# A change to a kernel

A Trainium2 kernel in Tile for eight cores. Each change is traced through the code before it is run; then its result is given, and at the end why.

## The inputs

From the reference program:

~~~python
D_MODEL = 1024
BATCH = 1
SEQ = 512
DEPTH = 2
GRID_W = 64
CTX_LEN = 256
D_MIX = D_MODEL
N_GROUPS_MIX = 4
GROUP_W = D_MIX // N_GROUPS_MIX
D_FF = 4 * D_MODEL
NORM_EPS = 1e-6
GN_EPS = 1e-5
CONV_K = 31
CONV_NORM_GROUPS = 4
RW_HEAD = 64
RW_HEADS = GROUP_W // RW_HEAD
RW_DECAY_LORA = 64
RW_A_LORA = 64
RW_GATE_LORA = 128
RW_LNX_EPS = 64e-5
POOL_WINDOWS = (2, 4, 8, 16)
POOL_CH = GROUP_W // len(POOL_WINDOWS)
MLA_HEADS = 4
MLA_NOPE = 64
MLA_ROPE = 32
MLA_V = 64
MLA_Q_RANK = 256
MLA_KV_RANK = 128
ROPE_BASE = 10000.0
Q_BLOCK = 128
N_CONV_IN = 2 * GROUP_W
N_POOL_IN = GROUP_W
N_Q_IN = MLA_Q_RANK
N_RW_IN = 3 * GROUP_W + RW_GATE_LORA + 2 * RW_DECAY_LORA + 2 * RW_A_LORA
N_KV_IN = MLA_KV_RANK + MLA_ROPE
OFF_POOL = N_CONV_IN
OFF_Q = OFF_POOL + N_POOL_IN
OFF_RW = OFF_Q + N_Q_IN
OFF_KV = OFF_RW + N_RW_IN
P_IN = OFF_KV + N_KV_IN
RW_R = 0
RW_K = GROUP_W
RW_V = 2 * GROUP_W
RW_G = 3 * GROUP_W
RW_W = RW_G + RW_GATE_LORA
RW_A = RW_W + 2 * RW_DECAY_LORA
~~~

The reference program's inputs, by name, type and shape, before any split over the cores:

~~~text
x: bfloat16 [1, 512, 1024]
c: bfloat16 [1, 1024]
ctx: bfloat16 [1, 256, 1024]
c_ctx: bfloat16 [1024]
ada_w: bfloat16 [2, 1024, 6144]
ada_b: bfloat16 [2, 6144]
norm1_g: bfloat16 [2, 1024]
norm2_g: bfloat16 [2, 1024]
w_in: bfloat16 [2, 1024, 2336]
w_out: bfloat16 [2, 1024, 1024]
conv_dw: bfloat16 [2, 31, 256]
conv_db: bfloat16 [2, 256]
conv_gn_g: bfloat16 [2, 256]
conv_gn_b: bfloat16 [2, 256]
conv_pw: bfloat16 [2, 256, 256]
pool_w: bfloat16 [2, 4, 64, 64]
pool_scale: bfloat16 [2, 256]
rw_mu_prev: bfloat16 [2, 1152]
rw_mu_next: bfloat16 [2, 1152]
rw_w0: bfloat16 [2, 2, 256]
rw_w2: bfloat16 [2, 2, 64, 256]
rw_a0: bfloat16 [2, 2, 256]
rw_a2: bfloat16 [2, 2, 64, 256]
rw_g2: bfloat16 [2, 128, 256]
rw_kk: bfloat16 [2, 256]
rw_ka: bfloat16 [2, 256]
rw_rk: bfloat16 [2, 4, 64]
rw_lnx_g: bfloat16 [2, 256]
rw_lnx_b: bfloat16 [2, 256]
mla_qn_g: bfloat16 [2, 256]
mla_wuq: bfloat16 [2, 256, 384]
mla_kvn_g: bfloat16 [2, 128]
mla_wukv: bfloat16 [2, 128, 512]
mlp_w1: bfloat16 [2, 1024, 4096]
mlp_w2: bfloat16 [2, 4096, 1024]
final_g: bfloat16 [1024]
~~~

## The kernel

This version passes the check below. Parts that the changes do not touch are left out, as marked.

~~~python
import numpy as np
import ml_dtypes
import concourse.bass as bass
from concourse import mybir
F = mybir.ActivationFunctionType
A = mybir.AluOpType
AX = mybir.AxisListType
BF = mybir.dt.bfloat16
F32 = mybir.dt.float32
G8 = [list(range(8))]
ALL8 = ("core_a", "core_b", "hbm")
HD = ("core_a", "core_b")
# ... lines 13 to 27 left out
        "rw_rk": (None, HD, None),
    }
# ... lines 30 to 36 stand in the diff
        bef = (idx[:, None] < idx[None, :]) if d == 0 else (idx[:, None] > idx[None, :])
        bef = bef.astype(np.float32)
        inc = bef + np.eye(64, dtype=np.float32)
        bd = (idx[:, None] // 8 == idx[None, :] // 8).astype(np.float32)
# ... lines 41 to 53 left out
        inv = np.zeros((128, 2, 96))
        for g, w in enumerate((2, 4, 8, 16)):
            for n, base, off in ((512, 64 * c, 0), (256, 32 * c, 64)):
                tt = base + np.arange(64 if n == 512 else 32)
# ... lines 58 to 64 stand in the diff
    shp = list(a.shape)
    shp[axis] = n
    return a.broadcast_to(shp)
def kernel(tc, ins, outs):
    nc = tc.nc
    V, S, P, T, DQ = nc.vector, nc.scalar, nc.gpsimd, nc.tensor, nc.sync
    cbn, cfn = host_tables()
    pid = nc.partition_id()
    cb_d = nc.inline_tensor(cbn, "cb_tab")
    cf_d = nc.inline_tensor(cfn, "cf_tab")
    id_d = nc.inline_tensor(np.eye(128, dtype=ml_dtypes.bfloat16), "id_tab")
    idf_d = nc.inline_tensor(np.eye(128, dtype=np.float32), "idf_tab")
    QS = [slice(0, 64), slice(64, 128)]
    SYNC = mybir.DependencyInfo(mybir.DependencyClass.Sync, mybir.DependencyReason.DATA)
# ... lines 79 to 91 stand in the diff
            return T.transpose(out, in_, ident)
        def act(out, in_, f, **k):
            return S.activation(out, in_, f, **k)
        def tt(out, a, b, op, eng=None):
            return (eng or V).tensor_tensor(out=out, in0=a, in1=b, op=op)
        def ts(out, a, s1, s2, op0, op1=A.bypass, eng=None):
            return (eng or V).tensor_scalar(out, a, s1, s2, op0, op1)
        def stt(out, a, s, b, op0, op1):
            return V.scalar_tensor_tensor(out=out, in0=a, scalar=s, in1=b, op0=op0, op1=op1)
        def exchange(pairs):
            with tc.collective(replica_groups=G8, shared_outs=[o for o, _, _ in pairs], sems=1) as cc:
                (recv,) = cc.sems
                inc = 0
                for o, i, k in pairs:
                    inc += cc.remote_dma_broadcast_einops(o, i, remote_sem=recv, **k)
                cc.wait_inc(recv, inc, acquire=[o for o, _, _ in pairs])
        cin = st("cin", [16, 128])
# ... lines 109 to 132 stand in the diff
        mUR = cb[:, 256:384]
        mINC = cb[:, 320:384]
# ... lines 135 to 144 stand in the diff
        ones_r = st("ones_r", [1, 128])
        V.memset(ones_r[:], 1.0)
        ones_f = st("ones_f", [96, 128], F32)
# ... lines 148 to 161 stand in the diff
        act(sth[:], p0[:, 0:16], F.Tanh, scale=0.5)
        sraw = st("sraw", [128, 16], F32)
        stt(sraw[:], sth[:], 1.0, p0[:, 0:16], A.add, A.mult)
# ... lines 165 to 181 stand in the diff
            Rh = st("prow_hd", [8, 64])
            P.dma_start(out=Rm[0:2, :], in_=ins["rw_mu_prev"][:, :])
            P.dma_start(out=Rm[2:4, :], in_=ins["rw_mu_next"][:, :])
            for j, ap in enumerate((ins["rw_kk"][:, :], ins["rw_ka"][:, :], ins["rw_a0"][:, 0], ins["rw_rk"][:, 0])):
# ... lines 186 to 215 left out
            par = st("par", [128, 2, 85], F32)
# ... lines 217 to 222 left out
        def conv_diags(l, eng):
            cvd = st("cvd", [128, 62, 64])
            for j in range(0, 62, 16):
                n = min(16, 62 - j)
                tt(cvd[:, j:j + n, :], bc(I2, 1, n), bc(pars[:, l, j:j + n], 2, 64), A.mult, eng=eng)
            return cvd
# ... lines 229 to 257 stand in the diff
            later(dep, W["pw"][:], ins["conv_pw"][l].rearrange("(k p) c -> p k c", p=128))
        def load_out(l, W, dep):
            W["out"] = st("w_out", [128, 8, 1024])
            wo = ins["w_out"][l].rearrange("(k p) c -> p k c", p=128)
            for k in range(0, 8, 2):
                later(dep, W["out"][:, k:k + 2, :], wo[:, k:k + 2, :])
        def load_mlp(l, W, dep):
            W["w1"] = st("w1", [128, 8, 512])
            w1 = ins["mlp_w1"][l].rearrange("(k p) c -> p k c", p=128)
            W["w2"] = st("w2", [128, 4, 1024])
            w2 = ins["mlp_w2"][l].rearrange("(k p) c -> p k c", p=128)
            for k in range(2):
                later(dep, W["w1"][:, 4 * k:4 * k + 4, :], w1[:, 4 * k:4 * k + 4, :])
            for k in range(2):
                later(dep, W["w2"][:, 2 * k:2 * k + 2, :], w2[:, 2 * k:2 * k + 2, :])
        def ada(l):
# ... lines 274 to 287 left out
            m6 = mod[:].rearrange("p r m s -> p (r m) s").rearrange("p (j k) s -> p j k s", k=8)
            gm = st(f"gm{l}", [128, 2, 8, 2], F32)
# ... lines 290 to 292 left out
        def rms_rep(n, pool=pa):
            sq = st("sq", [128, 8, 96])
# ... lines 295 to 302 left out
            dg = st("dg", [96, 96], F32)
            ts(dg[0:n, 0:n], identf[0:n, 0:n], r[0:n], None, A.mult)
            p2 = pool()
            mm(p2[:, 0:n], ones_f[0:n, :], dg[0:n, 0:n])
            return p2
        def norm_mod(dst, pieces, gmi, m6, jb, n, done, lo=None):
            segs = [sg for sg in SEG if sg[1] < n]
            engs = {0: V, 1: P}
            xg = st("xg", [128, 8, 96], F32, tag="YB")
            for s, a, b in segs:
                tt(xg[:, :, a:b], x[:, :, a:b], bc(gmi[:, :, s], 2, b - a), A.mult, eng=engs[s])
            R = rms_rep(n)
            for i, pc in enumerate(pieces):
# ... lines 316 to 322 stand in the diff
                    e = engs[1 - s]
                    tt(xg[:, :, a:b], xg[:, :, a:b], bc(m6[:, jb, :, s], 2, b - a), A.add, eng=e)
                    tt(lo[:, :, a:b], xg[:, :, a:b], dst(a, b), A.subtract, eng=e)
            return last
# ... lines 327 to 333 left out
        def layer(l, W, m6, gm, hooks):
            NT = 96 if l == 0 else 64
            HT = NT // 2
            par = pars[:, l]
            muc = lambda g, j: parM[:, 4 * g + 2 * j + l:4 * g + 2 * j + l + 1]
            hdc = lambda j: parM[:, 16 + 2 * j + l:17 + 2 * j + l]
            NB = 3 if l == 0 else 2
# ... lines 341 to 352 stand in the diff
            scr2 = st("scr2", [96, 128], tag="sqk")
            act(scr2[:], pq[0:96, 256:384], F.Square, accum_out=ss2[:, 1:2])
            ssv = st("ssv", [96, 2], F32)
            ts(ssv[:, 0:1], ss2[:, 0:1], 1.0 / 256, 1e-6, A.mult, A.add)
# ... lines 357 to 380 left out
            pt = pb()
# ... lines 382 to 388 left out
            pt = pb(BF)
# ... lines 390 to 394 left out
            S.copy(ctm[:], pt[0:96, 128:256])
            ckv = st("ckv", [128, 8, 2, 96])
            ckt = st("ckt", [96, 8, 128])
            krT = st("krT", [96, 8, 96])
# ... lines 399 to 424 stand in the diff
                for i0, n, base in ((0, 2, 0), (2, 4, 257)):
# ... lines 426 to 437 stand in the diff
                    return buf[r0:r0 + 64, o:o + 128 * n].rearrange("q (i u) -> q i u", u=128)[:, :, 0:64]
                o2 = o - 64
                return buf[r0:r0 + 64, o2:o2 + 128 * n].rearrange("q (i u) -> q i u", u=128)[:, :, 64:128]
            zw = shift(0, 0)
            th = st("th", [128, 384])
            act(th[:], zw[:, 0:384], F.Tanh)
# ... lines 444 to 449 stand in the diff
            zks = st("zks", [128, 384])
            S.copy(zks[:], zk[:, 0:384])
            kkr = st("kkr", [128, 384])
            ts(kkr[:], zks[:], hdc(0), None, A.mult)
            sqk = st("sqk", [128, 384])
            act(sqk[:], zk[:, 0:384], F.Square, scale=hdc(0))
            ssk = pa()
            for i in range(6):
                for q in QS:
                    mm(ssk[q, i:i + 1], sqk[q, 64 * i:64 * i + 64], ones_c[q, :])
# ... lines 460 to 482 stand in the diff
            ts(lw[:].rearrange("p i k -> p (i k)"), sg[:], -CDEC, -CDEC, A.mult, A.add)
            a0h = st("a0h", [128, 1], F32)
            ts(a0h[:], hdc(2), 0.5, None, A.mult)
# ... lines 486 to 489 left out
            for hh in range(2):
                pl = pa()
# ... lines 492 to 511 left out
            AR = st("AR", [128, 6, 2, 64])
# ... lines 513 to 524 left out
            BK = st("BK", [128, 6, 2, 64])
# ... lines 526 to 532 left out
            def mmp(f, lhsT, rhs, i0=0, n=6):
                ps = pa()
# ... lines 535 to 541 left out
            Q = st("Q0", [128, 6, 64])
            U = st("U0", [128, 6, 64])
# ... lines 544 to 546 left out
            for hh in range(2):
                sl = slice(3 * hh, 3 * hh + 3)
                pu = mmp(0, lambda i, q: BK[q, i, 0, :], flat2(AR), 3 * hh, 3)
# ... lines 550 to 583 left out
            pu, pv = mmp(0, sel(Q), sel(U)), mmp(0, sel(U), sel(Q))
            U2, Q2 = ev("U2", pu, S), ev("Q2", pv, V)
            pu, pv = mmp(0, sel(Q2), sel(U2)), mmp(0, sel(U2), sel(M1))
# ... lines 587 to 605 left out
            ts(rkb[:], hdc(3).broadcast_to([128, 64]), 1.0, None, A.mult)
            lo = slice(64, 128)
            v = lambda t: t[lo, 0:384].rearrange("p (i t) -> p i t", t=64)
# ... lines 609 to 615 stand in the diff
                    mm(pk[lo, o], BK[q, i, 1, :], Rt[q, i, :])
# ... lines 617 to 623 stand in the diff
            P.tensor_copy(SVb[lo], SVf[lo])
# ... lines 625 to 655 left out
            YB = st("YB", [64, 2, 12, 64])
# ... lines 657 to 665 left out
            YR = st("YR", [64, 8, 2, 96])
            prs = [(YR[:, :, a, 0:64], YB[:, a, 4:12, :], dict(rearrange="R v S t -> S v R t")) for a in range(2)]
            if l == 0:
# ... lines 669 to 674 stand in the diff
            pt = pb(BF)
            for hh in range(4):
                o = 64 * (hh % 2)
                tr(pt[o:o + 64, 128 * (hh // 2):128 * (hh // 2) + 128], wkv4[:, hh, 0, :], ident[:])
# ... lines 679 to 712 left out
            pt = pb(BF)
# ... lines 714 to 738 left out
            def flip(pr, o):
                pt = pb(BF)
# ... lines 741 to 743 left out
            inv = {}
            for hp in range(2):
                s1, s2 = pb(), pb()
# ... lines 747 to 749 left out
                pr = sb.tile([128, 8, 96], BF, name="pr", tag="pr", bufs=2)
# ... lines 751 to 756 left out
                prc = sb.tile([128, 8, 96], BF, name="pr", tag="pr", bufs=2)
# ... lines 758 to 767 left out
            for hp in range(2):
                for e in range(2):
                    hh = 2 * hp + e
# ... lines 771 to 779 left out
            for hp in range(2):
                pt = pb(BF)
                for e in range(2):
                    q = slice(64 * e, 64 * e + 64)
                    tr(pt[q, 0:64], yt[q, hp, :], ident[q, q])
                S.copy(yat[:, hp, 0:64], pt[:, 0:64])
            if l == 0:
                pt = pb(BF)
# ... lines 788 to 922 stand in the diff
                po = pa()
                for m in range(m0, m0 + nm):
                    o = po[:, NT * (m - m0):NT * (m - m0) + NT]
                    ms = slice(128 * m, 128 * m + 128)
                    for n_, (k, src) in enumerate(((0, ycv), (1, ycv), (4, ypl), (5, ypl), (6, yat), (7, yat), (2, yrw), (3, yrw))):
                        mm(o, W["out"][:, k, ms], src[:, k % 2, 0:NT], start=(n_ == 0), stop=(n_ == 7))
# ... lines 929 to 945 stand in the diff
                            hooks["gathered2"](first)
                    rl = sb.tile([128, 384], BF, name="rl", tag="rl", bufs=3)
                    act(rl[:, 0:NC], ph[:, 0:NC], F.Relu)
                    tt(hid[:, m, c].rearrange("p r t -> p (r t)"), rl[:, 0:NC], rl[:, 0:NC], A.mult)
# ... lines 950 to 956 stand in the diff
                    src = ph[:, 0:NC].rearrange("p (r t) -> p r t", t=HT)
                    if m % 2:
                        S.copy(dst, src)
                    else:
# ... lines 961 to 978 stand in the diff
            load_out(0, W0, inst)
            load_mlp(0, W0, inst)
            aw1["t"] = st("ada_w", [128, 8, 768], tag="big2")
# ... lines 982 to 997 stand in the diff
        xr = st("xr", [128, 8, 96], F32, tag="YB")
        tt(xr[:, :, 0:64], x[:, :, 0:64], bc(R[:, 0:64], 1, 8), A.mult)
        for k in range(8):
            ts(xo[:, k, :], xr[:, k, 0:64], pars[:, 0, 77 + k:78 + k], None, A.mult)
        pt = pa(BF)
# ... lines 1003 to 1008 left out
        DQ.dma_start(out=outs[0][0].rearrange("(r p) f -> p r f", p=64), in_=oall[:])
~~~

## The check

Each version is built for the chip and then run in the instruction-level simulator with its race detector on. The run must end, and the outputs must be finite and agree with the reference within bounds. A version can fail by a data race, a semaphore race, a deadlock, NaN or inf, wrong values, a read of memory that it has not written, or a refusal by the build. The simulator fills memory that was never written with NaN and refuses most reads of bytes that still belong to an earlier tile. Tile gives a tile its slot at its first write; tiles of one tag take their slots in the order in which the code first writes them, while other ready work may be reordered; a deadlock over slots is found when the kernel is built.

## Change 1, to the kernel above

~~~diff
--- before.py
+++ after.py
@@ -30,7 +30,7 @@
 def host_tables():
     idx = np.arange(64)
     cb = np.zeros((8, 128, 512), np.float32)
-    cf = np.zeros((8, 128, 2 + 64 + 192), np.float32)
+    cf = np.zeros((8, 128, 2 + 64 + 192 + 1), np.float32)
     freq = 10000.0 ** (-np.arange(8) / 8.0)
     for c in range(8):
         d = c % 2
@@ -58,7 +58,9 @@
                 lo = np.clip(tt - w // 2, 0, n)
                 hi = np.clip(tt + w - w // 2, 0, n)
                 inv[64 * (g % 2):64 * (g % 2) + 64, g // 2, off:off + len(tt)] = 1.0 / (hi - lo)
-        cf[c, :, 66:] = inv.reshape(128, 192)
+        cf[c, :, 66:258] = inv.reshape(128, 192)
+        hp = (c // 2) % 2
+        cf[c, 64 * hp:64 * hp + 64, 258] = 1.0
     return cb.astype(ml_dtypes.bfloat16), cf
 def bc(ap, axis, n):
     a = ap.unsqueeze(axis)
@@ -79,13 +81,15 @@
     hd64 = (pid // 2) * 64
     d64 = (pid % 2) * 64
     with tc.sbuf_pool(name="sb", bufs=1) as sb, tc.psum_pool(name="pA", bufs=4) as pA, \
-            tc.psum_pool(name="pB", bufs=4) as pB:
+            tc.psum_pool(name="pB", bufs=2) as pB, tc.psum_pool(name="pC", bufs=2) as pC:
         def st(name, shape, dt=BF, tag=None):
             return sb.tile(list(shape), dt, name=name, tag=tag or name)
         def pa(dt=F32):
             return pA.tile([128, 512 if dt == F32 else 1024], dt, tag="a", name="psa")
         def pb(dt=F32):
             return pB.tile([128, 512 if dt == F32 else 1024], dt, tag="b", name="psb")
+        def pc(dt=F32):
+            return pC.tile([128, 512 if dt == F32 else 1024], dt, tag="c", name="psc")
         def mm(out, lhsT, rhs, start=True, stop=True):
             return T.matmul(out, lhsT, rhs, start=start, stop=stop, skip_group_check=True)
         def tr(out, in_, ident):
@@ -109,24 +113,24 @@
         DQ.dma_start(out=cin[0:8, :], in_=ins["c"][0].rearrange("(k p) -> k p", p=128))
         S.dma_start(out=cin[8:16, :], in_=ins["c_ctx"][:].rearrange("(k p) -> k p", p=128))
         ident = st("ident", [128, 128])
-        DQ.dma_start(out=ident[:], in_=id_d[:, :])
+        S.dma_start(out=ident[:], in_=id_d[:, :])
         r128 = lambda ap: ap.rearrange("l (k p) -> k l p", p=128)
         RA = st("prowA", [32, 2, 128])
         V.memset(RA[:], 0.0)
+        aw0 = st("ada_w", [128, 8, 768], tag="big2")
+        for m in range(3):
+            DQ.dma_start(out=aw0[:, :, 256 * m:256 * m + 256], in_=ins["ada_w"][0].rearrange("(k p) c -> p k c", p=128)[:, :, 256 * m:256 * m + 256])
         S.dma_start(out=RA[16:22], in_=r128(ins["ada_b"]))
         S.dma_start(out=RA[0:8], in_=r128(ins["norm1_g"]))
         S.dma_start(out=RA[8:16], in_=r128(ins["norm2_g"]))
         xin = st("xin", [96, 1024], tag="ckt")
         DQ.dma_start(out=xin[0:64, :], in_=ins["x"][0])
         DQ.dma_start(out=xin[64:96, :], in_=ins["ctx"][0])
-        aw0 = st("ada_w", [128, 8, 768], tag="big2")
-        for m in range(3):
-            DQ.dma_start(out=aw0[:, :, 256 * m:256 * m + 256], in_=ins["ada_w"][0].rearrange("(k p) c -> p k c", p=128)[:, :, 256 * m:256 * m + 256])
         identf = st("identf", [128, 128], F32)
         V.tensor_copy(identf[:], ident[:])
         cb = st("cb", [128, 512])
         P.dma_start(out=cb[:], in_=cb_d[bass.ds(pid, 1)].rearrange("a p f -> (a p) f"))
-        cf = st("cf", [128, 258], F32)
+        cf = st("cf", [128, 259], F32)
         P.dma_start(out=cf[:], in_=cf_d[bass.ds(pid, 1)].rearrange("a p f -> (a p) f"))
         TRI = cb[:, 0:128]
         mQA = cb[:, 128:256]
@@ -135,10 +139,11 @@
         mUo = cb[:, 384:448]
         I2 = cb[:, 448:512]
         dsel = cf[:, 0:2]
+        hmask = cf[:, 258:259]
         cosT = cf[0:96, 2:34]
         sinT = cf[0:96, 34:66]
         invc = cf[:, 66:258].rearrange("p (a t) -> p a t", a=2)
-        ones64 = st("ones64", [128, 64], F32)
+        ones64 = st("ones64", [128, 64])
         V.memset(ones64[:], 1.0)
         ones_c = st("ones_c", [128, 1])
         V.memset(ones_c[:], 1.0)
@@ -148,14 +153,14 @@
         V.memset(ones_f[:], 1.0)
         mhalf = st("mhalf", [128, 8], F32)
         V.memset(mhalf[:], -0.5)
-        hT = st("hT", [128, 10, 8, 96])
-        P.memset(hT[:, 0], 0.0)
-        P.memset(hT[:, 9], 0.0)
-        pbufs = [st(f"pbuf{i}", [128, 771]) for i in range(3)]
-        for q in pbufs:
-            P.memset(q[:, 0:1], 0.0)
-            P.memset(q[:, 257:258], 0.0)
-            P.memset(q[:, 770:771], 0.0)
+        hflat = st("hflat", [128, 6144])
+        Eall = st("Eall", [128, 10, 5, 64])
+        P.memset(Eall[:, 0], 0.0)
+        P.memset(Eall[:, 9], 0.0)
+        pb3 = st("pb3", [128, 3, 771])
+        P.memset(pb3[:, :, 0:1], 0.0)
+        P.memset(pb3[:, :, 257:258], 0.0)
+        P.memset(pb3[:, :, 770:771], 0.0)
         p0 = pa(BF)
         tr(p0[:, 0:16], cin[:], ident[0:16, 0:16])
         sth = st("sth", [128, 16], F32)
@@ -165,17 +170,17 @@
         svec = st("svec", [128, 4, 8])
         ts(svec[:, 0:2].rearrange("p s k -> p (s k)"), sraw[:], 0.5, None, A.mult)
         stt(svec[:, 2:4].rearrange("p s k -> p (s k)"), sraw[:], 0.5, svec[:, 0:2].rearrange("p s k -> p (s k)"), A.mult, A.subtract)
+        parA = st("parA", [128, 2, 32], F32)
+        p0 = pa(BF)
+        for l in range(2):
+            tr(p0[:, 32 * l:32 * l + 32], RA[:, l, :], ident[0:32, 0:32])
+        V.tensor_copy(parA[:].rearrange("p l c -> p (l c)"), p0[:, 0:64])
         x = st("x", [128, 8, 96], F32)
         p0 = pa(BF)
         for k in range(8):
             tr(p0[:, 96 * k:96 * k + 96], xin[:, 128 * k:128 * k + 128], ident[0:96, 0:96])
         V.tensor_copy(x[:].rearrange("p k t -> p (k t)"), p0[:, 0:768])
         SEG = ((0, 0, 64), (1, 64, 96))
-        parA = st("parA", [128, 2, 32], F32)
-        p0 = pa(BF)
-        for l in range(2):
-            tr(p0[:, 32 * l:32 * l + 32], RA[:, l, :], ident[0:32, 0:32])
-        V.tensor_copy(parA[:].rearrange("p l c -> p (l c)"), p0[:, 0:64])
         def load_params():
             R = st("prow", [85, 2, 128])
             Rm = st("prow_mu", [4, 1152], tag="Wt")
@@ -229,29 +234,29 @@
         def load_in(l):
             W = {}
             wi = ins["w_in"][l].rearrange("(k p) c -> p k c", p=128)
+            W["rwg"] = st("w_rwg", [128, 8, 1152])
+            for k in range(0, 8, 2):
+                DQ.dma_start(out=W["rwg"][:, k:k + 2, :], in_=wi[:, k:k + 2, 1024:2176])
             W["qkv"] = st("w_qkv", [128, 8, 416])
-            W["rw"] = st("w_rw", [128, 8, 320])
             DQ.dma_start(out=W["qkv"][:, :, 0:256], in_=wi[:, :, 768:1024])
             DQ.dma_start(out=W["qkv"][:, :, 256:416], in_=wi[:, :, 2176:2336])
-            for j, off in enumerate((d64 + 1024 + 896, d64 + 1024 + 1024, hd64 + 1024, hd64 + 1024 + 256, hd64 + 1024 + 512)):
-                DQ.dma_start(out=W["rw"][:, :, 64 * j:64 * j + 64], in_=wi[:, :, bass.ds(off, 64)])
             for nm in ("w2d", "a2d", "w0", "poolw"):
                 W[nm] = SW[nm][:, l]
             return W
+        def load_cp(l, W):
+            wi = ins["w_in"][l].rearrange("(k p) c -> p k c", p=128)
+            W["cp"] = st("w_cp", [128, 8, 768], tag="big2")
+            for k in range(0, 8, 4):
+                DQ.dma_start(out=W["cp"][:, k:k + 4, :], in_=wi[:, k:k + 4, 0:768])
         def later(dep, out, in_):
             d = DQ.dma_start(out=out, in_=in_)
             if dep is not None:
                 tc.add_manual_dep(d.ins, dep.ins.name, SYNC, reason="weights behind the exchange")
         def load_mix(l, W, dep):
-            wi = ins["w_in"][l].rearrange("(k p) c -> p k c", p=128)
             W["wukv"] = st("wukv", [128, 512])
             later(dep, W["wukv"][:], ins["mla_wukv"][l])
             W["wuq"] = st("wuq", [128, 2, 384])
             later(dep, W["wuq"][:], ins["mla_wuq"][l].rearrange("(k p) c -> p k c", p=128))
-            W["loc"] = st("w_loc", [128, 8, 896])
-            for c in range(0, 768, 256):
-                later(dep, W["loc"][:, :, c:c + 256], wi[:, :, c:c + 256])
-            later(dep, W["loc"][:, :, 768:896], wi[:, :, 1792:1920])
             W["g2"] = st("g2", [128, 256])
             later(dep, W["g2"][:], ins["rw_g2"][l])
             W["pw"] = st("pw", [128, 2, 256])
@@ -316,7 +321,9 @@
                 for s, a, b in pc:
                     tt(xg[:, :, a:b], xg[:, :, a:b], bc(R[:, a:b], 1, 8), A.mult)
                 for s, a, b in pc:
-                    last = tt(dst(a, b), xg[:, :, a:b], bc(m6[:, jb, :, s], 2, b - a), A.add, eng=engs[s])
+                    o_ = tt(dst(a, b), xg[:, :, a:b], bc(m6[:, jb, :, s], 2, b - a), A.add, eng=engs[s])
+                    if s == 0:
+                        last = o_
                 done(i)
             if lo is not None:
                 for s, a, b in segs:
@@ -341,12 +348,48 @@
             h = st("h", [128, 8, 96])
             hlo = st("hlo", [128, 8, 96])
             hlast = norm_mod(lambda a, b: h[:, :, a:b], [SEG], gm[:, 0], m6, 0, 96, lambda i: None, hlo)
-            exchange([(hT[:, 1:9], h[:], dict(repeat="R p k t -> S p R k t"))])
             hooks["normed"](hlast)
-            pq = pb()
-            for a, src in enumerate((h, hlo)):
+            wr = W["rwg"]
+            wrk = wr[:, :, 0:512].rearrange("p k (a h c) -> p k h a c", a=2, h=4)
+            wwa = wr[:, :, 896:1152].rearrange("p k (a d c) -> p k d a c", a=2, d=2)
+            def fm(ps, j, w):
                 for k in range(8):
-                    mm(pq[0:96, 0:416], src[:, k, :], W["qkv"][:, k, :], start=(a + k == 0), stop=(a + k == 8))
+                    mm(ps[:, 96 * j:96 * j + 96], w(k), h[:, k, :], start=(k == 0), stop=(k == 7))
+            src = st("srcW", [128, 8, 3, 96], tag="hid")
+            sv = src[:].rearrange("p (h d) m t -> p h d m t", d=2)
+            own = st("own5", [128, 5, 96])
+            Ev = Eall[:, 1:9]
+            with tc.manual_schedule(engines={mybir.EngineType.PE}):
+                p1, p2 = pa(), pa()
+                for d in range(2):
+                    fm(p1, d, lambda k: wwa[:, k, d])
+                for hh in range(3):
+                    fm(p1, 2 + hh, lambda k: wrk[:, k, hh])
+                t3 = lambda p, a, b: p[:, 96 * a:96 * b].rearrange("p (a t) -> p a t", t=96)
+                S.copy(sv[:, :, :, 0, :], bc(t3(p1, 0, 2), 1, 4))
+                V.tensor_copy(sv[:, 0:3, :, 1, :], bc(t3(p1, 2, 5), 2, 2))
+                fm(p2, 0, lambda k: wrk[:, k, 3])
+                for a in range(2):
+                    fm(p2, 1 + a, lambda k: wr[:, k, 512 + 128 * a:640 + 128 * a])
+                S.copy(sv[:, 3, :, 1, :], bc(p2[:, 0:96], 1, 2))
+                V.tensor_copy(src[:, 0:4, 2, :], bc(p2[:, 96:192], 1, 4))
+                S.copy(src[:, 4:8, 2, :], bc(p2[:, 192:288], 1, 4))
+                exchange([(pb3[:, :, 258:770].rearrange("p m (R t) -> p R m t", t=64), src[:, :, :, 0:64], dict(rearrange="R p S m t -> S p R m t")),
+                          (pb3[:, :, 1:257].rearrange("p m (R t) -> p R m t", t=32), src[:, :, :, 64:96], dict(rearrange="R p S m t -> S p R m t"))])
+                pq = pb()
+                for a, hs in enumerate((h, hlo)):
+                    for k in range(8):
+                        mm(pq[0:96, 0:416], hs[:, k, :], W["qkv"][:, k, :], start=(a + k == 0), stop=(a + k == 8))
+                p3_, p4_ = pc(), pc()
+                for j in range(4):
+                    fm(p3_, (2, 3, 0, 1)[j], lambda k: W["cp"][:, k, 128 * (2, 3, 0, 1)[j]:128 * (2, 3, 0, 1)[j] + 128])
+                for a in range(2):
+                    fm(p4_, a, lambda k: W["cp"][:, k, 512 + 128 * a:640 + 128 * a])
+                fm(p4_, 2, lambda k: wr[:, k, 768:896])
+            tcg = st("tcg", [128, 192], F32)
+            act(tcg[:], p3_[:, 192:384], F.Tanh, scale=0.5)
+            stt(own[:, 0:2, :].rearrange("p a t -> p (a t)"), tcg[:], 1.0, p3_[:, 0:192], A.add, A.mult)
+            S.copy(own[:, 2:5, :].rearrange("p a t -> p (a t)"), p4_[:, 0:288])
             ss2 = st("ss2", [96, 2], F32)
             scr = st("scr", [96, 256], tag="kkr")
             act(scr[:], pq[0:96, 0:256], F.Square, accum_out=ss2[:, 0:1])
@@ -399,26 +442,20 @@
             exchange([(ckv[:], QN[:, 2], dict(repeat="R p a t -> S p R a t")),
                       (krT[:], krm[:], dict(repeat="R p t -> S p R t")),
                       (ckt[:], ctm[:], dict(repeat="R p t -> S p R t"))])
-            hv = hT[:, 1:9]
-            for g, M in ((0, 128), (1, 128), (2, 64)):
-                pc, pl = pa(), pa()
-                for k in range(8):
-                    w = W["rw"][:, k, 128 * g:128 * g + M]
-                    first = mm(pc[0:M, 0:256], w, hv[:, :, k, 64:96], start=(k == 0), stop=(k == 7))
-                    if g == k == 0:
-                        hooks["gathered"](first)
-                    mm(pl[0:M, :], w, hv[:, :, k, 0:64], start=(k == 0), stop=(k == 7))
-                S.copy(pbufs[g][0:M, 1:257], pc[0:M, 0:256])
-                V.tensor_copy(pbufs[g][0:M, 258:770], pl[0:M, :])
+            exchange([(Ev[:, :, :, 0:16], own[:, :, 0:16], dict(repeat="R p f t -> S p R f t")),
+                      (Ev[:, :, :, 16:64], own[:, :, 48:96], dict(repeat="R p f t -> S p R f t"))])
             dgs = []
             for g in range(3):
-                M = 64 if g == 2 else 128
+                M = 128
                 c0 = st(f"c0_{g}", [128, 1], F32)
                 tt(c0[0:M], muc(g, 0)[0:M], muc(g, 1)[0:M], A.add)
                 ts(c0[0:M], c0[0:M], -1.0, 1.0, A.mult, A.add)
                 dg = st(f"dgs{g}", [128, 3, 64])
                 for s, col in ((0, muc(g, 0)[0:M]), (1, c0[0:M]), (2, muc(g, 1)[0:M])):
-                    ts(dg[0:M, s, :], I2[0:M], col, None, A.mult)
+                    if g == 2:
+                        ts(dg[:, s, :], I2, col, hmask, A.mult, A.mult)
+                    else:
+                        ts(dg[:, s, :], I2, col, None, A.mult)
                 dgs.append(dg)
             def shift(g, r0):
                 z = pa()
@@ -426,12 +463,14 @@
                     for s in range(3):
                         for p in range(2):
                             o = base + 64 * p + s
-                            src = pbufs[g][r0:r0 + 64, o:o + 128 * n - 64 * p]
+                            src = pb3[r0:r0 + 64, g, o:o + 128 * n - 64 * p]
                             if p == 0:
                                 src = src.rearrange("q (i u) -> q i u", u=128)[:, :, 0:64]
                             else:
-                                src = bass_strided(pbufs[g], r0, o, n)
-                            mm(z[64 * p:64 * p + 64, 64 * i0:64 * i0 + 64 * n], dgs[g][r0:r0 + 64, s, :], src, start=(s == 0), stop=(s == 2))
+                                src = bass_strided(pb3[:, g], r0, o, n)
+                            first = mm(z[64 * p:64 * p + 64, 64 * i0:64 * i0 + 64 * n], dgs[g][r0:r0 + 64, s, :], src, start=(s == 0), stop=(s == 2))
+                            if g == r0 == i0 == s == p == 0:
+                                hooks["gathered"](first)
                 return z
             def bass_strided(buf, r0, o, n):
                 if o + 128 * n <= 771:
@@ -444,6 +483,16 @@
             za = shift(0, 64)
             zal = st("zal", [128, 384])
             V.tensor_copy(zal[:], za[:, 0:384])
+            pw_ = pa()
+            mm(pw_[:, 0:384], ones_r[:], bc(W["w0"], 1, 6), start=True, stop=False)
+            for i in range(6):
+                for p in range(2):
+                    q = slice(64 * p, 64 * p + 64)
+                    mm(pw_[q, 64 * i:64 * i + 64], th[q, 64 * i:64 * i + 64], W["w2d"][q], start=False, stop=True)
+            pal = pa()
+            for p in range(2):
+                q = slice(64 * p, 64 * p + 64)
+                mm(pal[q, 0:384], W["a2d"][q], zal[q, :])
             v3 = lambda t: t[:].rearrange("p (i t) -> p i t", t=64)
             p3 = lambda t: t[:, 0:384].rearrange("p (i t) -> p i t", t=64)
             zk = shift(1, 64)
@@ -460,23 +509,13 @@
             D2 = st("D2", [128, 6], F32)
             ts(D2[:], ssk[:, 0:6], 1e-24, None, A.max)
             V.reciprocal(D2[:], D2[:])
-            dD = st("dD", [128, 6, 64], F32)
+            dD = st("dD", [128, 6, 64])
             tt(dD[:], bc(I2, 1, 6), bc(D2[:], 2, 64), A.mult)
             pD = pa()
             for q in QS:
                 mm(pD[q, 0:384], ones64[q, :], dD[q].rearrange("p i t -> p (i t)"))
             kkn = st("kkn", [128, 384])
             tt(kkn[:], kkr[:], pD[:, 0:384], A.mult)
-            pw_ = pa()
-            mm(pw_[:, 0:384], ones_r[:], bc(W["w0"], 1, 6), start=True, stop=False)
-            for i in range(6):
-                for p in range(2):
-                    q = slice(64 * p, 64 * p + 64)
-                    mm(pw_[q, 64 * i:64 * i + 64], th[q, 64 * i:64 * i + 64], W["w2d"][q], start=False, stop=True)
-            pal = pa()
-            for p in range(2):
-                q = slice(64 * p, 64 * p + 64)
-                mm(pal[q, 0:384], W["a2d"][q], zal[q, :])
             sg = st("sgw", [128, 384])
             act(sg[:], pw_[:, 0:384], F.Tanh, scale=0.5)
             lw = st("lw", [128, 6, 64])
@@ -609,7 +648,7 @@
             par2 = lambda t, p: t[lo].rearrange("v (i p) t -> v i p t", p=2)[:, :, p, :]
             for p in range(2):
                 q = slice(64 * p, 64 * p + 64)
-                pk, pbn, pv_ = pa(), pa(), pa()
+                pk, pbn, pv_ = pc(), pc(), pc()
                 for i in range(6):
                     c = 2 * i + p
                     o = slice(64 * i, 64 * i + 64)
@@ -617,7 +656,7 @@
                     mm(pbn[lo, o], rkd[q, 64 * i:64 * i + 64], rkb[q, :])
                     base = (0 if c < 4 else 1) + 64 * c
                     for s in range(3):
-                        mm(pv_[lo, o], pbufs[2][0:64, base + s:base + s + 64], dgs[2][0:64, s, :], start=(s == 0), stop=(s == 2))
+                        mm(pv_[lo, o], pb3[:, 2, base + s:base + s + 64], dgs[2][:, s, :], start=(s == 0), stop=(s == 2))
                 tt(par2(Rkm, p), v(pk), bc(mINC[lo], 1, 6), A.mult)
                 S.copy(par2(SVf, p), v(pv_))
                 tt(par2(BV, p), v(pbn), par2(SVf, p), A.mult)
@@ -669,6 +708,117 @@
                 prs += [(YR[:, :, a, 64:96], YB[:, a, 0:4, :].rearrange("v c (u t) -> v (c u) t", t=32),
                          dict(rearrange="R v S t -> S v R t")) for a in range(2)]
             exchange(prs)
+            def groupnorm(src_ps, eps, nm):
+                s6 = st(nm + "s6", [96, 4, 6], F32)
+                mv = st(nm + "mv", [96, 4, 2], F32)
+                for g in range(4):
+                    V.bn_stats(s6[0:NT, g, :], src_ps[:, 64 * g:64 * g + 64])
+                    V.bn_aggr(mv[0:NT, g, :], s6[0:NT, g, :])
+                ve = st(nm + "ve", [96, 4], F32)
+                ts(ve[0:NT], mv[0:NT, :, 1], eps, None, A.add)
+                rs = st(nm + "rs", [96, 4], F32)
+                tt(rs[0:NT], ve[0:NT], mhalf[0:NT, 0:4], A.pow, eng=P)
+                xh = st(nm + "xh", [96, 256])
+                for g in range(4):
+                    ts(xh[0:NT, 64 * g:64 * g + 64], src_ps[:, 64 * g:64 * g + 64], mv[0:NT, g, 0:1], rs[0:NT, g:g + 1], A.subtract, A.mult)
+                return xh
+            yrp = pa()
+            for hh in range(4):
+                for d in range(2):
+                    mm(yrp[0:NT, 64 * hh:64 * hh + 64], YR[:, 2 * hh + d, 0, 0:NT], I2[0:64, :], start=(d == 0), stop=(d == 1))
+            xhr = groupnorm(yrp[0:NT, 0:256], 64e-5, "rg_")
+            pbs = pa()
+            for hh in range(4):
+                for d in range(2):
+                    mm(pbs[64 * (hh % 2):64 * (hh % 2) + 64, 96 * (hh // 2):96 * (hh // 2) + NT], I2[0:64, :], YR[:, 2 * hh + d, 1, 0:NT], start=(d == 0), stop=(d == 1))
+            pt = pa(BF)
+            for a in range(2):
+                tr(pt[:, 96 * a:96 * a + NT], xhr[0:NT, 128 * a:128 * a + 128], ident[0:NT, 0:NT])
+            yrw = st("yrw", [128, 2, 96])
+            yrt = st("yrt", [128, 2, 96], F32)
+            for a in range(2):
+                act(yrt[:, a, 0:NT], pt[:, 96 * a:96 * a + NT], F.Identity, scale=par[:, 73 + a:74 + a], bias=par[:, 75 + a:76 + a])
+                tt(yrt[:, a, 0:NT], yrt[:, a, 0:NT], pbs[:, 96 * a:96 * a + NT], A.add)
+            u5 = st("u5", [128, 5, 3, 62])
+            def nslot(s, a):
+                return Eall[:, bass.ds(pid + s, 1)].rearrange("p o f (g c) -> p (o f) g c", c=32)[:, :, 0:NB - 1, a:a + 15]
+            P.tensor_copy(u5[:, :, 0, 15:62], own[:, :, 0:47])
+            P.tensor_copy(u5[:, :, 1, 0:47], own[:, :, 17:64])
+            if NB == 3:
+                P.tensor_copy(u5[:, :, 2, 15:47], own[:, :, 64:96])
+            P.tensor_copy(u5[:, :, 0:NB:2, 0:15], nslot(0, 17))
+            P.tensor_copy(u5[:, :, 1:NB, 47:62], nslot(2, 0))
+            up = u5[:, 2:4]
+            pgs = u5[:, 4]
+            uc = u5[:, 0:2]
+            s2 = st("s2", [128, 2, 3, 62], F32)
+            s4 = st("s4", [128, 2, 3, 62], F32)
+            s8 = st("s8", [128, 3, 62], F32, tag="s8")
+            win = st("win", [128, 2, 3, 32], F32)
+            for a in range(2):
+                tt(s2[:, a, 0:NB, 1:62], up[:, a, 0:NB, 0:61], up[:, a, 0:NB, 1:62], A.add, eng=P)
+                tt(s4[:, a, 0:NB, 2:61], s2[:, a, 0:NB, 1:60], s2[:, a, 0:NB, 3:62], A.add, eng=P)
+            tt(s8[:, 0:NB, 4:59], s4[:, 1, 0:NB, 2:57], s4[:, 1, 0:NB, 6:61], A.add, eng=P)
+            P.tensor_copy(win[0:64, 0, 0:NB], s2[0:64, 0, 0:NB, 15:47])
+            P.tensor_copy(win[64:128, 0, 0:NB], s4[64:128, 0, 0:NB, 15:47])
+            P.tensor_copy(win[0:64, 1, 0:NB], s8[0:64, 0:NB, 15:47])
+            tt(win[64:128, 1, 0:NB], s8[64:128, 0:NB, 11:43], s8[64:128, 0:NB, 19:51], A.add, eng=P)
+            dl = st("dl", [128, 2, 3, 32])
+            ypl = st("ypl", [128, 2, 96])
+            for a in range(2):
+                iv = invc[:, a, 0:NT].rearrange("p (b t) -> p b t", t=32)
+                tt(win[:, a, 0:NB], win[:, a, 0:NB], iv, A.mult, eng=P)
+                tt(dl[:, a, 0:NB], win[:, a, 0:NB], up[:, a, 0:NB, 15:47], A.subtract, eng=P)
+                pp = pc()
+                mm(pp[:, 0:NT], W["poolw"][:, a, :], dl[:, a, 0:NB].rearrange("p b t -> p (b t)"))
+                act(ypl[:, a, 0:NT], pp[:, 0:NT], F.Copy, scale=par[:, 68 + a:69 + a])
+            cg = st("cg", [128, 1], F32)
+            tt(cg[:], muc(3, 0), muc(3, 1), A.add)
+            ts(cg[:], cg[:], -1.0, 1.0, A.mult, A.add)
+            zg = st("zg", [128, 3, 32], F32)
+            ts(zg[:, 0:NB], pgs[:, 0:NB, 15:47], cg[:], None, A.mult)
+            stt(zg[:, 0:NB], pgs[:, 0:NB, 14:46], muc(3, 0), zg[:, 0:NB], A.mult, A.add)
+            stt(zg[:, 0:NB], pgs[:, 0:NB, 16:48], muc(3, 1), zg[:, 0:NB], A.mult, A.add)
+            tg = st("tg", [128, 96], F32)
+            act(tg[:, 0:NT], zg[:, 0:NB].rearrange("p b t -> p (b t)"), F.Tanh, scale=0.5)
+            sgt = st("sgt", [128, 96])
+            ts(sgt[:, 0:NT], tg[:, 0:NT], 0.5, 0.5, A.mult, A.add)
+            pgt = pc()
+            for a in range(2):
+                mm(pgt[:, 96 * a:96 * a + NT], W["g2"][:, 128 * a:128 * a + 128], sgt[:, 0:NT])
+            gate = st("gate", [128, 2, 96])
+            S.copy(gate[:, :, 0:NT], pgt[:, 0:192].rearrange("p (h t) -> p h t", t=96)[:, :, 0:NT])
+            tt(yrw[:, :, 0:NT], yrt[:, :, 0:NT], gate[:, :, 0:NT], A.mult)
+            cv = st("cv", [128, 2, 96])
+            for a in range(2):
+                pcv = pc()
+                for j in range(31):
+                    for q in QS:
+                        mm(pcv[q, 0:NT], hooks["cvd"][q, 2 * j + a, :], uc[q, a, 0:NB, j:j + 32], start=(j == 0), stop=(j == 30))
+                act(cv[:, a, 0:NT], pcv[:, 0:NT], F.Identity, scale=0.5, bias=par[:, 62 + a:63 + a])
+            pt = pc(BF)
+            for a in range(2):
+                tr(pt[0:NT, 128 * a:128 * a + 128], cv[:, a, 0:NT], ident[:])
+            xh = groupnorm(pt[0:NT, 0:256], 1e-5, "cg_")
+            pt2 = pc(BF)
+            for a in range(2):
+                tr(pt2[:, 96 * a:96 * a + NT], xh[0:NT, 128 * a:128 * a + 128], ident[0:NT, 0:NT])
+            gh = st("gh", [128, 4], F32)
+            ts(gh[:], par[:, 64:68], 0.5, None, A.mult)
+            zc = st("zc", [128, 2, 96], F32)
+            tcv = st("tcv", [128, 2, 96], F32)
+            scv = st("scv", [128, 2, 96])
+            for a in range(2):
+                o = pt2[:, 96 * a:96 * a + NT]
+                act(zc[:, a, 0:NT], o, F.Identity, scale=gh[:, a:a + 1], bias=gh[:, 2 + a:3 + a])
+                act(tcv[:, a, 0:NT], o, F.Tanh, scale=gh[:, a:a + 1], bias=gh[:, 2 + a:3 + a])
+                stt(scv[:, a, 0:NT], tcv[:, a, 0:NT], 1.0, zc[:, a, 0:NT], A.add, A.mult)
+            ycv = st("ycv", [128, 2, 96])
+            for m in range(2):
+                pcv = pc()
+                for a in range(2):
+                    mm(pcv[:, 0:NT], W["pw"][:, a, 128 * m:128 * m + 128], scv[:, a, 0:NT], start=(a == 0), stop=(a == 1))
+                S.copy(ycv[:, m, 0:NT], pcv[:, 0:NT])
             sc = 96.0 ** -0.5
             wq4 = W["wuq"][:].rearrange("p k (h c) -> p k h c", h=4)
             wkv4 = W["wukv"][:].rearrange("p (h two v) -> p h two v", h=4, two=2)
@@ -788,135 +938,6 @@
                 tr(pt[0:64, 0:128], yt[:, 2, :], ident[:])
                 for hh in range(4):
                     S.copy(yat[64 * (hh % 2):64 * (hh % 2) + 64, hh // 2, 64:96], pt[0:64, 32 * hh:32 * hh + 32])
-            hh_ = st("hh", [128, 8, 3, 62])
-            def hslot(s, a, b):
-                return hT[:, bass.ds(pid + s, 1), :, a:b].rearrange("p o k t -> p (o k) t")
-            P.tensor_copy(hh_[:, :, 0, 0:15], hslot(0, 49, 64))
-            P.tensor_copy(hh_[:, :, 0, 15:62], h[:, :, 0:47])
-            P.tensor_copy(hh_[:, :, 1, 0:47], h[:, :, 17:64])
-            P.tensor_copy(hh_[:, :, 1, 47:62], hslot(2, 0, 15))
-            if NB == 3:
-                P.tensor_copy(hh_[:, :, 2, 0:15], hslot(0, 81, 96))
-                P.tensor_copy(hh_[:, :, 2, 15:47], h[:, :, 64:96])
-                P.tensor_copy(hh_[:, :, 2, 47:62], hslot(2, 64, 79))
-            NH = 62 * NB
-            def proj(cols):
-                p = pb()
-                for k in range(8):
-                    mm(p[:, 0:NH], W["loc"][:, k, cols:cols + 128], hh_[:, k, 0:NB, :].rearrange("p b t -> p (b t)"), start=(k == 0), stop=(k == 7))
-                return p
-            pg = proj(768)
-            pgs = st("pgs", [128, 3, 62], F32)
-            S.copy(pgs[:, 0:NB].rearrange("p b t -> p (b t)"), pg[:, 0:NH])
-            cg = st("cg", [128, 1], F32)
-            tt(cg[:], muc(3, 0), muc(3, 1), A.add)
-            ts(cg[:], cg[:], -1.0, 1.0, A.mult, A.add)
-            zg = st("zg", [128, 3, 32], F32)
-            ts(zg[:, 0:NB], pgs[:, 0:NB, 15:47], cg[:], None, A.mult)
-            stt(zg[:, 0:NB], pgs[:, 0:NB, 14:46], muc(3, 0), zg[:, 0:NB], A.mult, A.add)
-            stt(zg[:, 0:NB], pgs[:, 0:NB, 16:48], muc(3, 1), zg[:, 0:NB], A.mult, A.add)
-            tg = st("tg", [128, 96], F32)
-            act(tg[:, 0:NT], zg[:, 0:NB].rearrange("p b t -> p (b t)"), F.Tanh, scale=0.5)
-            sgt = st("sgt", [128, 96])
-            ts(sgt[:, 0:NT], tg[:, 0:NT], 0.5, 0.5, A.mult, A.add)
-            pgt = pb()
-            for a in range(2):
-                mm(pgt[:, 96 * a:96 * a + NT], W["g2"][:, 128 * a:128 * a + 128], sgt[:, 0:NT])
-            gate = st("gate", [128, 2, 96])
-            S.copy(gate[:, :, 0:NT], pgt[:, 0:192].rearrange("p (h t) -> p h t", t=96)[:, :, 0:NT])
-            uc = st("uc", [128, 2, 3, 62])
-            for a in range(2):
-                pu, pgc = proj(128 * a), proj(256 + 128 * a)
-                tcg = st(f"tcg{a}", [128, 186], F32)
-                act(tcg[:, 0:NH], pgc[:, 0:NH], F.Tanh, scale=0.5)
-                stt(uc[:, a, 0:NB, :].rearrange("p b t -> p (b t)"), tcg[:, 0:NH], 1.0, pu[:, 0:NH], A.add, A.mult)
-            cv = st("cv", [128, 2, 96])
-            for a in range(2):
-                pcv = pb()
-                for j in range(31):
-                    for q in QS:
-                        mm(pcv[q, 0:NT], hooks["cvd"][q, 2 * j + a, :], uc[q, a, 0:NB, j:j + 32], start=(j == 0), stop=(j == 30))
-                act(cv[:, a, 0:NT], pcv[:, 0:NT], F.Identity, scale=0.5, bias=par[:, 62 + a:63 + a])
-            def groupnorm(src_ps, eps, nm):
-                s6 = st(nm + "s6", [96, 4, 6], F32)
-                mv = st(nm + "mv", [96, 4, 2], F32)
-                for g in range(4):
-                    V.bn_stats(s6[0:NT, g, :], src_ps[:, 64 * g:64 * g + 64])
-                    V.bn_aggr(mv[0:NT, g, :], s6[0:NT, g, :])
-                ve = st(nm + "ve", [96, 4], F32)
-                ts(ve[0:NT], mv[0:NT, :, 1], eps, None, A.add)
-                rs = st(nm + "rs", [96, 4], F32)
-                tt(rs[0:NT], ve[0:NT], mhalf[0:NT, 0:4], A.pow, eng=P)
-                xh = st(nm + "xh", [96, 256])
-                for g in range(4):
-                    ts(xh[0:NT, 64 * g:64 * g + 64], src_ps[:, 64 * g:64 * g + 64], mv[0:NT, g, 0:1], rs[0:NT, g:g + 1], A.subtract, A.mult)
-                return xh
-            pt = pb(BF)
-            for a in range(2):
-                tr(pt[0:NT, 128 * a:128 * a + 128], cv[:, a, 0:NT], ident[:])
-            xh = groupnorm(pt[0:NT, 0:256], 1e-5, "cg_")
-            pt2 = pb(BF)
-            for a in range(2):
-                tr(pt2[:, 96 * a:96 * a + NT], xh[0:NT, 128 * a:128 * a + 128], ident[0:NT, 0:NT])
-            gh = st("gh", [128, 4], F32)
-            ts(gh[:], par[:, 64:68], 0.5, None, A.mult)
-            zc = st("zc", [128, 2, 96], F32)
-            tcv = st("tcv", [128, 2, 96], F32)
-            scv = st("scv", [128, 2, 96])
-            for a in range(2):
-                o = pt2[:, 96 * a:96 * a + NT]
-                act(zc[:, a, 0:NT], o, F.Identity, scale=gh[:, a:a + 1], bias=gh[:, 2 + a:3 + a])
-                act(tcv[:, a, 0:NT], o, F.Tanh, scale=gh[:, a:a + 1], bias=gh[:, 2 + a:3 + a])
-                stt(scv[:, a, 0:NT], tcv[:, a, 0:NT], 1.0, zc[:, a, 0:NT], A.add, A.mult)
-            ycv = st("ycv", [128, 2, 96])
-            for m in range(2):
-                pcv = pb()
-                for a in range(2):
-                    mm(pcv[:, 0:NT], W["pw"][:, a, 128 * m:128 * m + 128], scv[:, a, 0:NT], start=(a == 0), stop=(a == 1))
-                S.copy(ycv[:, m, 0:NT], pcv[:, 0:NT])
-            up = st("up", [128, 2, 3, 62], F32)
-            for a in range(2):
-                pp = proj(512 + 128 * a)
-                S.copy(up[:, a, 0:NB].rearrange("p b t -> p (b t)"), pp[:, 0:NH])
-            s2 = st("s2", [128, 2, 3, 62], F32)
-            s4 = st("s4", [128, 2, 3, 62], F32)
-            s8 = st("s8", [128, 3, 62], F32, tag="tcg0")
-            win = st("win", [128, 2, 3, 32], F32)
-            for a in range(2):
-                tt(s2[:, a, 0:NB, 1:62], up[:, a, 0:NB, 0:61], up[:, a, 0:NB, 1:62], A.add, eng=P)
-                tt(s4[:, a, 0:NB, 2:61], s2[:, a, 0:NB, 1:60], s2[:, a, 0:NB, 3:62], A.add, eng=P)
-            tt(s8[:, 0:NB, 4:59], s4[:, 1, 0:NB, 2:57], s4[:, 1, 0:NB, 6:61], A.add, eng=P)
-            P.tensor_copy(win[0:64, 0, 0:NB], s2[0:64, 0, 0:NB, 15:47])
-            P.tensor_copy(win[64:128, 0, 0:NB], s4[64:128, 0, 0:NB, 15:47])
-            P.tensor_copy(win[0:64, 1, 0:NB], s8[0:64, 0:NB, 15:47])
-            tt(win[64:128, 1, 0:NB], s8[64:128, 0:NB, 11:43], s8[64:128, 0:NB, 19:51], A.add, eng=P)
-            dl = st("dl", [128, 2, 3, 32])
-            ypl = st("ypl", [128, 2, 96])
-            for a in range(2):
-                iv = invc[:, a, 0:NT].rearrange("p (b t) -> p b t", t=32)
-                tt(win[:, a, 0:NB], win[:, a, 0:NB], iv, A.mult, eng=P)
-                tt(dl[:, a, 0:NB], win[:, a, 0:NB], up[:, a, 0:NB, 15:47], A.subtract, eng=P)
-                pp = pb()
-                mm(pp[:, 0:NT], W["poolw"][:, a, :], dl[:, a, 0:NB].rearrange("p b t -> p (b t)"))
-                act(ypl[:, a, 0:NT], pp[:, 0:NT], F.Copy, scale=par[:, 68 + a:69 + a])
-            yrp = pa()
-            for hh in range(4):
-                for d in range(2):
-                    mm(yrp[0:NT, 64 * hh:64 * hh + 64], YR[:, 2 * hh + d, 0, 0:NT], I2[0:64, :], start=(d == 0), stop=(d == 1))
-            xhr = groupnorm(yrp[0:NT, 0:256], 64e-5, "rg_")
-            pbs = pa()
-            for hh in range(4):
-                for d in range(2):
-                    mm(pbs[64 * (hh % 2):64 * (hh % 2) + 64, 96 * (hh // 2):96 * (hh // 2) + NT], I2[0:64, :], YR[:, 2 * hh + d, 1, 0:NT], start=(d == 0), stop=(d == 1))
-            pt = pa(BF)
-            for a in range(2):
-                tr(pt[:, 96 * a:96 * a + NT], xhr[0:NT, 128 * a:128 * a + 128], ident[0:NT, 0:NT])
-            yrw = st("yrw", [128, 2, 96])
-            yrt = st("yrt", [128, 2, 96], F32)
-            for a in range(2):
-                act(yrt[:, a, 0:NT], pt[:, 96 * a:96 * a + NT], F.Identity, scale=par[:, 73 + a:74 + a], bias=par[:, 75 + a:76 + a])
-                tt(yrt[:, a, 0:NT], yrt[:, a, 0:NT], pbs[:, 96 * a:96 * a + NT], A.add)
-            tt(yrw[:, :, 0:NT], yrt[:, :, 0:NT], gate[:, :, 0:NT], A.mult)
             hooks["mixed"]()
             nm = 512 // NT if l else 4
             for m0 in range(0, 8, nm):
@@ -929,17 +950,17 @@
                 resid(po[:, 0:nm * NT].rearrange("p (m t) -> p m t", t=NT), m0, nm, 0, [sg for sg in SEG if sg[1] < NT], m6, 2)
             PCS = [[(0, 0, 48)], [(0, 48, 64), (1, 64, 96)]] if l == 0 else [[(0, 0, 32)], [(0, 32, 64)]]
             h2 = [st(f"h2_{c}", [128, 8, HT], tag=("kkn", "zks")[c]) for c in range(2)]
-            hflat = hT[:].rearrange("p s k t -> p (s k t)")
             NP8 = 64 * HT
             blk = [hflat[:, NP8 * c:NP8 * c + NP8].rearrange("p (r k t) -> p r k t", r=8, k=8) for c in range(2)]
             def send(c):
                 exchange([(blk[c], h2[c][:], dict(repeat="R p k t -> S p R k t"))])
-            norm_mod(lambda a, b: h2[a // HT][:, :, a % HT:a % HT + b - a], PCS, gm[:, 1], m6, 3, NT, send)
+            n2last = norm_mod(lambda a, b: h2[a // HT][:, :, a % HT:a % HT + b - a], PCS, gm[:, 1], m6, 3, NT, send)
+            hooks["normed2"](n2last)
             NC = 8 * HT
             hid = st("hid", [128, 4, 2, 8, HT])
             for c in range(2):
                 for m in range(4):
-                    ph = pb()
+                    ph = pa()
                     for k in range(8):
                         first = mm(ph[:, 0:NC], W["w1"][:, k, 128 * m:128 * m + 128], blk[c][:, :, k, :], start=(k == 0), stop=(k == 7))
                         if c == m == k == 0:
@@ -950,7 +971,7 @@
             mo = st("mo", [128, 2, 8, 8, HT], tag="big2")
             for c in range(2):
                 for m in range(8):
-                    ph = pb()
+                    ph = pa()
                     for k in range(4):
                         mm(ph[:, 0:NC], W["w2"][:, k, 128 * m:128 * m + 128], hid[:, k, c].rearrange("p r t -> p (r t)"), start=(k == 0), stop=(k == 3))
                     dst = mo[:, c, :, m, :]
@@ -961,18 +982,18 @@
                         V.tensor_copy(dst, src)
                 exchange([(blk[c], mo[:, c], dict(rearrange="R p S m t -> S p R m t"))])
             for c in range(2):
-                pr = pa()
+                pr = pb()
                 for r in range(8):
                     mm(pr[:, 0:NC], ident[:], blk[c][:, r], start=(r == 0), stop=(r == 7))
                 resid(pr[:, 0:NC].rearrange("p (m t) -> p m t", t=HT), 0, 8, HT * c, PCS[c], m6, 5)
         m60, gm0 = ada(0)
         pars, parM, SW = load_params()
         W0 = load_in(0)
+        load_cp(0, W0)
         aw1, nx, cvds = {}, {}, {}
         def normed0(inst):
             with tc.issue_after(inst.ins):
-                cvds[0] = conv_diags(0, V)
-            hk0["cvd"] = cvds[0]
+                hk0["cvd"] = conv_diags(0, V)
         def gathered0(inst):
             load_mix(0, W0, inst)
             load_poolw()
@@ -982,16 +1003,19 @@
             src = ins["ada_w"][1].rearrange("(k p) c -> p k c", p=128)
             for m in range(3):
                 later(inst, aw1["t"][:, :, 256 * m:256 * m + 256], src[:, :, 256 * m:256 * m + 256])
+            nx["W"] = load_in(1)
         def mixed0():
-            nx["W"] = load_in(1)
             nx["mod"] = ada(1)
         def gathered2_0(inst):
             load_mix(1, nx["W"], inst)
             load_out(1, nx["W"], inst)
-            hk1["cvd"] = conv_diags(1, P)
-        hk0 = dict(normed=normed0, gathered=gathered0, mixed=mixed0, gathered2=gathered2_0)
-        hk1 = dict(normed=lambda i: None, gathered=lambda i: load_mlp(1, nx["W"], i), mixed=lambda: None, gathered2=lambda i: None)
+        def normed2_0(inst):
+            with tc.issue_after(inst.ins):
+                hk1["cvd"] = conv_diags(1, V)
+        hk0 = dict(normed2=normed2_0, normed=normed0, gathered=gathered0, mixed=mixed0, gathered2=gathered2_0)
+        hk1 = dict(normed2=lambda i: None, normed=lambda i: None, gathered=lambda i: load_mlp(1, nx["W"], i), mixed=lambda: None, gathered2=lambda i: None)
         layer(0, W0, m60, gm0, hk0)
+        load_cp(1, nx["W"])
         layer(1, nx["W"], *nx["mod"], hk1)
         R = rms_rep(64)
         xo = st("xo", [128, 8, 64], tag="h")
~~~

### Trace

1. The hunks in order.
   - `cf` grows to 259 columns, with a half mask in column 258.
   - PSUM pools become pA 4, pB 2, pC 2.
   - Start-up DMAs are reordered. `ones64` becomes bf16.
   - `hT` and `pbufs` become `hflat` [128,6144], `Eall` [128,10,5,64] and `pb3` [128,3,771].
   - `load_in` loads `w_rwg`, and `load_cp` loads `w_cp` under tag `big2`. `w_loc` goes.
   - `norm_mod` returns the last s=0 add.
   - The all-gather of h becomes local projections, an all-to-all into `pb3` and a halo exchange into `Eall`.
   - `dgs[2]` covers 128 rows with `hmask`. `shift` calls the gathered hook, and the w/a matmuls move up.
   - `dD` becomes bf16. `pk`, `pbn`, `pv_` move to pC.
   - The local branches move before attention. MLP tiles use pA, and hooks move.

2. PSUM space: 4+2+2 is 8 banks of 2 KiB, exactly what exists. `p1` ends at column 480, `p2` and `p4_` at 288, `p3_` at 384. All are below 512.

3. SBUF. Removed bytes per partition: 15360 (`hT`), 5120, 14336, 2976, 744, 1488, 744, 1488, total 42256. Added: 12288, 6400, 18432, 960, 1860, 768, 744, total 41452. `pb3` equals the three `pbufs`. `srcW` is 4608 under `hid`'s 6144. Growth is negative.

4. Do the weight columns match? `wwa[:, k, d]` takes 896+128a+64d: w, then a, for direction d. `wrk[:, k, hh]` takes 256a+64hh: r, then k. V takes 512+128a, heads 2a and 2a+1. Core 0 receives d=0, head 0. Core 5 is head 2, d=1: `sv[:,2,1]` holds `p1` slot 1 and slot 4, and `src[:,4:8,2]` holds heads 2 and 3. Core 7 takes head 3 from `p2` slot 0. Each agrees with `(pid // 2)` and `(pid % 2)`.

5. Which half holds v? For core 5, `(c // 2) % 2` is 0, head 2 in rows 0-63. For core 7 it is 1, head 3 in rows 64-127. `dgs[2]` zeroes the other half, and the K=128 matmul sums the wanted half only. The two pointer scalars are both fp32, and the Trainium skill's scalar operand page requires that two pointer scalars in one instruction share a dtype.

6. Who writes `muc(2, j)` on rows 64-127? The old code read only `[0:M]` with M=64, while the new code reads all 128. `parM` is built in lines 186 to 215, which are left out. Rows 64-127 would have to hold the v mix values too. The printed lines neither show nor refute this, so it stays open.

7. Receive layout. Latent lands at 258:770 with R step 64, context at 1:257 with R step 32. Columns 0, 257 and 770 keep the memset zeros. In `shift`, the largest start is 257+64+2=323 and 323+448=771, inside the row.

8. Halo. `Eall` columns 0:16 hold tokens 0-15, and 16:64 hold 48-95. `nslot(0,17)` gives columns 17-31 and 49-63, tokens 49-63 and 81-95. `nslot(2,0)` gives columns 0-14 and 32-46, tokens 0-14 and 64-78. With NB=3, `0:NB:2` is blocks 0 and 2, and `1:NB` is 1 and 2. With NB=2 each is one block. Block 0 is filled by 0:15 and 15:62, block 1 by 0:47 and 47:62, block 2 by 15, 32 and 15 columns. `pid + 2` reaches slot 9, zeroed by memset. A zero projection equals the old projection of zero h.

9. `own`: the j order fills slots 2,3,0,1 with matching weight columns, so 192:384 is the gate and 0:192 the value. Its `stt` has one PSUM input. A later `start` clears bits of the bank, not data, as the Trainium skill's PSUM page says, and each earlier group is already complete.

10. Three tiles over two pC slots: is there a cycle? At i=0 `pk` and `pbn` take both slots and `pv_` waits. `pk` is released by `tt(par2(Rkm, p), v(pk), ...)`, which needs `pk` matmuls for i=1..5. Those follow `pv_` in the code but do not depend on it, and this code lies outside `manual_schedule`, so they may go ahead. `pk` is then read and freed, and `pv_` enters. `pbn` is read with `SVf` from `pv_` and then freed. For p=1 the same order repeats. No cycle closes.

11. Inside the PE manual block the tiles are `p1`, `p2` (pA), `pq` (pB), `p3_`, `p4_` (pC): no pool exceeds its slots. The copies and the exchange feed no matmul in the block.

12. pB at two slots: `s1, s2` fill it. `flip` needs one more, but it works on `pr`, an SBUF tile. Lines 747 to 767 are left out. The natural release is the read of the scores. The visible `pb` calls show no third live tile.

13. Tag `big2` in first-write order: `aw0`, `w_cp` 0, `aw1`, `mo` 0, `w_cp` 1, `mo` 1. Each previous tile's readers stand earlier in the code. `w_cp` 0 is read in the manual block before the gathered hook writes `aw1`. `ada(1)` reads `aw1` before `mo`. `load_cp(1)` follows `layer(0)`. `load_in(1)` in `gathered0` waits only for layer 0's projections, already behind it, and `nx["W"]` exists before `gathered2_0` uses it.

14. Can a remote write overtake a local read of `pb3`, `Eall` or `hflat` in layer 1? Each destination is in `shared_outs`, for which the collective holds peers until the receiver's ready signal. Reads of the old contents are tile accesses before that.

15. `hk1["cvd"]` is now written on V after `n2last`. The s=0 rule makes `n2last` a V instruction, and layer 0's conv reads of the tag come earlier. The hook runs before layer 1.

16. Precision: `dD` in bf16 rounds D2 by at most about 0.4 percent, and `kkn` was bf16 already. Both matmul operands are now bf16. GpSimd's new copies touch only SBUF.

17. Name `pc`: in `norm_mod` it is a local loop variable, and in `layer` the old assignment `pc, pl = pa(), pa()` is removed, so the function stays reachable.

18. Weighing: no printed line yields a certain fault. The riskiest new access is the 128-row read of `muc(2, j)`, whose writer is not printed. Next is the third pC tile, closed by the independence of the remaining `pk` matmuls. The forecast is a pass, with the open point as its main doubt.

Verdict before the run: it passes the check (chance of passing: 66 in 100).

### Result

The version was refused by the build.

~~~text
AssertionError: matmul: the stationary operand (lhsT) lowers to [[9216, 128], [128, 2], [1, 64]], which must be a [K, M] pattern with exactly one free dimension (got 3 dims including the partition dim); slice or rearrange lhsT so its free dims merge (the compiler back end: "RHS AP can only have one free dimension")
~~~

## Why change 1 failed

Another version passed the same check. Against the failing version (the hunks that bear on the fault; 4 others are left out):

~~~diff
--- before.py
+++ after.py
@@ -354,11 +354,15 @@
             wwa = wr[:, :, 896:1152].rearrange("p k (a d c) -> p k d a c", a=2, d=2)
             def fm(ps, j, w):
                 for k in range(8):
-                    mm(ps[:, 96 * j:96 * j + 96], w(k), h[:, k, :], start=(k == 0), stop=(k == 7))
-            src = st("srcW", [128, 8, 3, 96], tag="hid")
-            sv = src[:].rearrange("p (h d) m t -> p h d m t", d=2)
+                    wk = w(k)
+                    if len(wk.shape) == 2:
+                        mm(ps[:, 96 * j:96 * j + 96], wk, h[:, k, :], start=(k == 0), stop=(k == 7))
+                    else:
+                        for a in range(2):
+                            mm(ps[64 * a:64 * a + 64, 96 * j:96 * j + 96], wk[:, a], h[:, k, :], start=(k == 0), stop=(k == 7))
+            src = st("srcW", [128, 3, 8, 96], tag="hid")
+            sv = src[:].rearrange("p m (h d) t -> p h d m t", d=2)
             own = st("own5", [128, 5, 96])
-            Ev = Eall[:, 1:9]
             with tc.manual_schedule(engines={mybir.EngineType.PE}):
                 p1, p2 = pa(), pa()
                 for d in range(2):
~~~

The deciding rule comes from the message: the stationary operand must be a [K, M] pattern with exactly one free dimension.

`W["rwg"]` is [128, 8, 1152], so one partition row is 8 × 1152 = 9216 elements. `wwa` rearranges columns 896:1152 from `(a d c)` to `d a c` with c = 64, so `a` steps 2 × 64 = 128. `wwa[:, k, d]` therefore lowers to [[9216, 128], [128, 2], [1, 64]], exactly the printed pattern. The two 64-column runs are 128 apart and cannot merge.

The call is `fm(p1, d, lambda k: wwa[:, k, d])`, which passes the view as `w(k)` to `mm`. It is likely the first such call, d = 0 and k = 0, which the message does not name. `wrk[:, k, hh]` has the same defect with step 256 and would be refused next.

The replaced kernel multiplied by `W["rw"][:, k, 128 * g:128 * g + M]`, one contiguous run, because the DMAs had already packed the columns.

The repair's new `fm` tests `len(wk.shape)` and, for a three-dimensional view, issues two matmuls with `wk[:, a]` (64 contiguous columns) into output partitions `64 * a:64 * a + 64`. That cures it: the same products land on the same rows. The halves lie in different quadrants, so by the Trainium skill's PSUM page one half's `start` does not clear the other's bits.

On a chip. The build refuses this version, so no program exists and nothing reaches a chip.

The trace in hindsight. Step 4 went wrong. It worked out that "`wwa[:, k, d]` takes 896+128a+64d" and closed on matching columns. It assumed that any view selecting the right columns can be a stationary operand, and never wrote out the access pattern. The offset it computed already contains the step of 128 against a run of 64, so two free dimensions were visible in its own formula. No step checked the access patterns of the new stationary operands for legality.

Step 6 left open the 128-row read of `muc(2, j)`. The build stopped before any value was computed, and the printed hunks of the passing version do not touch that read, but 4 hunks are left out, so it stays open here. Step 14 rested on the collective's ready signal, which no printed line names. Step 3's sums recount correctly, though it left out 4 bytes for `cf` and the bytes saved by `ones64` and `dD`.

To carry over. When a change replaces a packed weight load by a rearranged view used as `lhsT`, write the lowered [step, count] pairs of one slice and confirm that its free dimensions merge into one. Selecting the right columns is not enough.
